# A change to a kernel

A Trainium2 kernel in raw Bass. Each change is traced through the code before it is run; then its result is given, and at the end why.

## The inputs

From the reference program:

~~~python
D_MODEL = 1024
BATCH = 1
SEQ = 1024
DEPTH = 1
N_MEM = 256
GDN_HEADS = 4
GDN_HEAD_DIM = 128
GDN_CONV = 4
GDN_CHUNK = 64
SWA_HEADS = 8
SWA_HEAD_DIM = 64
DILATED_BRANCHES = ((128, 1), (512, 4), (2048, 16))
SWA_BLOCK = 128
MEM_HEADS = 4
MEM_HEAD_DIM = D_MODEL // MEM_HEADS
D_FF = 2816
EPS = 1e-6
GDN_W = GDN_HEADS * GDN_HEAD_DIM
SWA_W = SWA_HEADS * SWA_HEAD_DIM
MIX_W = GDN_W + SWA_W
IN_SIZES = (GDN_W, GDN_W, GDN_W, GDN_W, GDN_HEADS, GDN_HEADS, SWA_W, SWA_W, SWA_W)
IN_COLS = sum(IN_SIZES)
IN_SPLITS = tuple(int(c) for c in np.cumsum(IN_SIZES)[:-1])
kernel_name = "hybrid_gdn_dilated_alibi_macaron_sandwich"
_drawn_inputs = setup_inputs
def setup_inputs(seed: int = 0) -> dict:
    key = jax.random.key(seed)
    ks = iter(jax.random.split(key, 40))
    nrm = lambda shape, fan_in: jax.random.normal(next(ks), shape, jnp.float32) * (fan_in ** -0.5)
    gain = lambda n: 1.0 + 0.05 * jax.random.normal(next(ks), (DEPTH, n), jnp.float32)
    x = jax.random.normal(next(ks), (BATCH, SEQ, D_MODEL), jnp.float32)
    mem = jax.random.normal(next(ks), (BATCH, N_MEM, D_MODEL), jnp.float32)
    a_log = jnp.log(jax.random.uniform(next(ks), (DEPTH, GDN_HEADS), jnp.float32, 1.0, 16.0))
    dt = jnp.exp(jax.random.uniform(next(ks), (DEPTH, GDN_HEADS), jnp.float32,
                                    np.log(1e-3), np.log(1e-1)))
    dt_bias = dt + jnp.log(-jnp.expm1(-dt))
    return {
        "x": x,
        "mem": mem,
        "ffn1_pre_g": gain(D_MODEL),
        "ffn1_w_gate": nrm((DEPTH, D_MODEL, D_FF), D_MODEL),
        "ffn1_w_up": nrm((DEPTH, D_MODEL, D_FF), D_MODEL),
        "ffn1_w_down": nrm((DEPTH, D_FF, D_MODEL), D_FF),
        "ffn1_post_g": gain(D_MODEL),
        "mix_pre_g": gain(D_MODEL),
        "w_in": nrm((DEPTH, D_MODEL, IN_COLS), D_MODEL),
        "gdn_conv_w": nrm((DEPTH, GDN_CONV, 3 * GDN_W), GDN_CONV),
        "gdn_a_log": a_log,
        "gdn_dt_bias": dt_bias,
        "gdn_norm_g": gain(GDN_HEAD_DIM),
        "w_out": nrm((DEPTH, MIX_W, D_MODEL), MIX_W),
        "mix_post_g": gain(D_MODEL),
        "mem_pre_g": gain(D_MODEL),
        "mem_kv_g": gain(D_MODEL),
        "mem_wq": nrm((DEPTH, D_MODEL, D_MODEL), D_MODEL),
        "mem_wk": nrm((DEPTH, D_MODEL, D_MODEL), D_MODEL),
        "mem_wv": nrm((DEPTH, D_MODEL, D_MODEL), D_MODEL),
        "mem_wo": nrm((DEPTH, D_MODEL, D_MODEL), D_MODEL),
        "mem_post_g": gain(D_MODEL),
        "ffn2_pre_g": gain(D_MODEL),
        "ffn2_w_gate": nrm((DEPTH, D_MODEL, D_FF), D_MODEL),
        "ffn2_w_up": nrm((DEPTH, D_MODEL, D_FF), D_MODEL),
        "ffn2_w_down": nrm((DEPTH, D_FF, D_MODEL), D_FF),
        "ffn2_post_g": gain(D_MODEL),
    }
def setup_inputs(seed=0):
    import zlib
    import numpy as np
    out = dict(_drawn_inputs(seed))
    spreads = {}
    factors = {'ffn2_pre_g': 2.937, 'ffn2_post_g': 4.208}
    for name, (base, spread) in spreads.items():
        noise = np.random.default_rng([zlib.crc32(name.encode()), seed]).standard_normal(out[name].shape)
        drawn = base * np.exp(spread * noise) if base else spread * noise
        out[name] = __import__('jax').numpy.asarray(drawn.astype(out[name].dtype))
    for name, factor in factors.items():
        out[name] = (out[name] * factor).astype(out[name].dtype)
    return out
~~~

## The kernel

This version passes the check below. Parts that the changes do not touch are left out, as marked.

~~~python
from contextlib import ExitStack
import math
import concourse.bass as bass
from concourse import mybir
F32 = mybir.dt.float32
F32R = mybir.dt.float32r
I32 = mybir.dt.int32
ACT = mybir.ActivationFunctionType
ALU = mybir.AluOpType
AXX = mybir.AxisListType.X
P = 128
D = 1024
# ... lines 13 to 15 left out
KT = D // P
TOK = 512
HALVES = S // TOK
TT = TOK // P
# ... lines 20 to 22 left out
EPS = 1e-6
GH, GD = 4, 128
AH, AD = 8, 64
GW = GH * GD
AB0 = 4 * GW
QB0 = AB0 + 2 * GH
LEVELS = (2, 4, 8, 16, 32, 64)
MH, MD = 4, 256
NEG = -1.0e30
FFN_STEPS = sum(CHUNKS) + len(CHUNKS) * (KT // 2)
GDN_STEPS = 2 * GW * 4 // (2 * P) // 2
ATT_STEPS = 3 * AH * AD // (2 * P)
MIX_STEPS = GDN_STEPS + 1 + ATT_STEPS + KT // 2
# ... lines 36 to 38 left out
MIX_0 = FFN1_0 + HALVES * FFN_STEPS
# ... lines 40 to 50 left out
def hybrid_layer(nc, t):
    ctx = ExitStack()
    with ctx:
        def sb(name, shape, dt=F32, scope=ctx):
            return scope.enter_context(nc.sbuf_tensor(name, shape, dt))
        def sem(name):
            return ctx.enter_context(nc.semaphore(name))
# ... lines 58 to 63 left out
        arena = sb("arena", [P, 16, 512])
        xn = arena[:, 0:8, :].rearrange("p (t c) n -> p t (c n)", t=TT)
        oT = arena[:, 8:16, :]
        ident = sb("ident", [P, P])
        ones = sb("ones", [P, P])
        tri_u = sb("tri_u", [P, P])
        tri_s = sb("tri_s", [P, P])
        m_lvl = sb("m_lvl", [P, 1 + len(LEVELS), P])
# ... lines 72 to 77 left out
        state = sb("state", [P, GH, GD])
# ... lines 79 to 83 left out
        half_pow = sb("half_pow", [P, 8])
        sm = sb("sm", [P, 24, 16])
# ... lines 86 to 91 left out
        cT, zT, kb0, vn0 = scoped([
            ("cT", [P, 12, TOK], F32), ("zT", [P, GH, TOK], F32),
# ... lines 94 to 97 left out
        kb1, vn1, qbT = cT[:, 0:4, :], cT[:, 4:8, :], cT[:, 8:12, :]
        kb = (kb0, kb1)
        vn = (vn0, vn1)
        def post_bufs(r):
            places = {1: (vn0[:, 0:2, :], vn0[:, 2:4, :], kb0[:, 0:2, :]),
                      2: (cT[:, 10:12, :], zT[:, 0:2, :], zT[:, 2:4, :]),
# ... lines 104 to 108 left out
            return arena[:, 0:8, :].rearrange("p a n -> p (a n)")[:, par * 2 * (TOK + 3):(par + 1) * 2 * (TOK + 3)].rearrange(
                "p (b n) -> p b n", b=2)
        def ptm(hd):
            return arena[:, 4 + 2 * (hd % 2):6 + 2 * (hd % 2), :]
        accp = [[ctx.enter_context(nc.psum_tensor(f"acc{a}{b}", [P, 512], F32)) for b in range(2)]
# ... lines 114 to 119 stand in the diff
            return [accp[0][0][:], accp[0][1][:]], accp[1][0][:], accp[1][1][:]
        LAST = ([FFN1_0 + (h + 1) * FFN_STEPS - 1 for h in range(HALVES)]
                + [MIX_0 + (h + 1) * MIX_STEPS - 1 for h in range(HALVES)]
                + [MEM_0 + (h + 1) * MEM_STEPS - 1 for h in range(HALVES)]
# ... lines 124 to 136 left out
        acc_free = sem("acc_free")
# ... lines 138 to 154 left out
        S_ = {n: sem(n) for n in (
            "ab_tr ab_sb ab_exp g_ok g_mm g_sb g_e g_be "
            "nat sq ssr v2 rs2 kq_n vb_ok em_x e_ok eb_ok kqt_tr kqt_sb kk a_ok t1 qk_ok u_tr u_sb "
            "as_ok lx lxs ly t_tr lu lt ks s_scl r_ok vnew vnew_sb o_mm st_ok o_ok o_sq o_ssr o_v o_rs on_ok "
            "on_tr mo_ok mx_hi mx_lo").split()}
# ... lines 160 to 165 left out
        def pairs_of(buf, s, second):
            return buf.rearrange("p (g t) -> p g t", t=2 * s)[:, :, s * second:s * second + s]
        def bc_h(v):
            return v.unsqueeze(2).to_broadcast([P, GH, P])
        def bc_m(m):
            return m.unsqueeze(1).to_broadcast([P, GH, P])
# ... lines 172 to 190 left out
        def _(sp):
            def load(p, par, blocks):
                if not isinstance(p, int) or p >= 2:
                    sp.wait_ge(w_lo_ok, p - 1)
                for dst, src in blocks:
                    sp.dma_start(dst, src).then_inc(w_landed[par], 16)
# ... lines 197 to 202 left out
            def ffn(p0, wg, wu, wd, before=None):
                f0 = 0
                for c, nf in enumerate(CHUNKS):
                    def up(p, j, par, f0=f0):
                        cs = slice((f0 + j) * P, (f0 + j + 1) * P) if isinstance(j, int) else bass.ds(j * P + f0 * P, P)
# ... lines 208 to 249 left out
        def _(pool):
# ... lines 251 to 278 left out
            def roots(ssq, rs, n0, n, own, own_n, done, scale=1.0 / D, eps=EPS):
                pool.tensor_scalar(rs[:, n0:n0 + n], ssq[:, n0:n0 + n], scale, eps, ALU.mult, ALU.add).then_inc(own, 1)
                pool.wait_ge(own, own_n)
                pool.tensor_tensor(rs[:, n0:n0 + n], rs[:, n0:n0 + n], half_pow[:, 0:n], ALU.pow).then_inc(done, 1)
# ... lines 283 to 285 left out
            def post(r):
# ... lines 287 to 289 left out
                elif r == 2:
                    pool.wait_ge(w_used, MIX_0 + MIX_STEPS - 3)
                elif r == 7:
                    pool.wait_ge(post_x, 7 * TT)
                name = ("ffn1_post_g", "mix_post_g", "mem_post_g", "ffn2_post_g")[r // 2]
                pool.dma_start(g_row, t[name][0].partition_broadcast(P)).then_inc(grow_in, 16)
                for k in range(TT):
                    n = r * TT + k
# ... lines 298 to 325 stand in the diff
                    pool.tensor_scalar(sm[:, 14, 0:4], sm[:, 14, 4:8], 1.0 / GD, EPS, ALU.mult, ALU.add).then_inc(S_["o_v"], 1)
                    pool.wait_ge(S_["o_v"], n + 1)
                    pool.tensor_tensor(sm[:, 14, 8:12], sm[:, 14, 0:4], half_pow[:, 0:4], ALU.pow).then_inc(S_["o_rs"], 1)
            def att(h):
# ... lines 330 to 332 left out
                for hd in range(AH):
# ... lines 334 to 342 left out
                    pool.tensor_scalar(bias, bias, 8.0 * 2.0 ** -(hd + 1), 0.0, ALU.mult, ALU.add).then_inc(B_["bias_i"], 1)
                    pool.wait_ge(B_["bias_i"], 3 * n + 2)
                    pool.wait_ge(B_["lm"], h + 1)
                    pool.tensor_tensor(bias, bias, arena[:, 12:14, :].rearrange("p a n -> p (a n)"), ALU.add).then_inc(B_["bias_i"], 1)
# ... lines 347 to 371 left out
        def _(pe):
# ... lines 373 to 378 left out
            def step(p, par, xh, xl, nk, n=TOK, blocks=2):
                pe.wait_ge(w_lo_ok, p + 1)
                if not isinstance(p, int) or p >= 2:
                    pe.wait_ge(acc_free, p - 1)
# ... lines 383 to 400 left out
            def post_tile(r, k):
                if k == 0:
                    pe.wait_ge(acc_free, LAST[r] + 1)
# ... lines 404 to 409 left out
            def first_down(p, nf, u0):
                par = p % 2
                pe.wait_ge(w_lo_ok, p + 1)
                pe.wait_ge(acc_free, p - 1)
# ... lines 414 to 448 left out
            def heads(buf):
                return buf.rearrange("p (h c) -> p h c", h=GH)
            def gdn(h):
                pe.wait_ge(acc_free, MIX_0 + h * MIX_STEPS + GDN_STEPS + 1)
                for l in range(TT):
                    last = pe.transpose(side[:, 0, l * 8:l * 8 + 8], arena[0:8, 15, l * P:(l + 1) * P], ident[0:8, 0:8])
                last.then_inc(S_["ab_tr"], 1)
                pe.wait_ge(S_["g_ok"], h + 1)
# ... lines 457 to 492 stand in the diff
                        m = 6 * n + v
                        pe.wait_ge(S_["as_ok"], m + 1)
                        if v:
                            pe.wait_ge(S_["lu"], m)
                        for hd in range(GH):
                            hs = slice(hd * P, (hd + 1) * P)
                            last = pe.matmul(pairs_of(side[:, 0, hs], s, 1), arena[:, 12 + v % 2, hs],
                                             pairs_of(arena[:, 10, hs], s, 1), start=True, stop=True)
                        last.then_inc(S_["lx"], 1)
                        if v:
                            for hd in range(GH):
                                hs = slice(hd * P, (hd + 1) * P)
                                last = pe.transpose(side[:, 2, hs], arena[:, 10, hs], ident[:])
                            last.then_inc(S_["t_tr"], 1)
                            pe.wait_ge(S_["lt"], 5 * n + v)
                        pe.wait_ge(S_["lxs"], m + 1)
# ... lines 509 to 541 stand in the diff
                    if l >= 2:
                        pe.wait_ge(B_["v_ok"], h * TT + l - 1)
                    else:
                        pe.wait_ge(S_["mo_ok"], (h + 1) * TT)
                    for b in range(4):
                        last = pe.transpose(side[:, l % 2, b * P:(b + 1) * P], arena[:, 8 + b, l * P:(l + 1) * P], ident[:])
# ... lines 548 to 550 left out
                def qk(u):
# ... lines 552 to 554 left out
                    rows = slice(64 * (hd % 2), 64 * (hd % 2) + 64)
# ... lines 556 to 563 left out
                def pv(u):
# ... lines 565 to 571 left out
                    for g in range(h + 1):
# ... lines 573 to 579 left out
                        if g == 0:
                            if u + 2 < len(units):
                                qk(u + 2)
                            if u >= 2:
                                pe.wait_ge(B_["o_ok"], n - 1)
# ... lines 585 to 593 left out
                pe.wait_ge(B_["o_ok"], (h + 1) * len(units))
# ... lines 595 to 602 left out
            def mem(h):
# ... lines 604 to 613 left out
                pe.wait_ge(acc_free, MEM_0 + h * MEM_STEPS + KT // 2)
# ... lines 615 to 645 left out
            for h in range(HALVES):
# ... lines 647 to 657 left out
                pe.wait_ge(acc_free, p + 1 + ATT_STEPS)
# ... lines 659 to 669 left out
            pe.wait_ge(acc_free, MEM_0)
# ... lines 671 to 697 left out
        def _(act):
# ... lines 699 to 706 left out
            def copy2(out, in_, s):
                act.activation(out, in_, ACT.Copy).then_inc(s, 1)
            def pre_a(q):
# ... lines 710 to 716 left out
                for k in range(nt):
                    src = memx[:, k, :] if q == 4 else x[:, (TT * (q % 2) if q < 4 else TT * ((q + 1) % 2)) + k, :]
                    if n0 + k:
                        act.wait_ge(pre_ssq, n0 + k)
                    act.activation(pre_junk, src, ACT.Square, accum_out=ssq_pre[:, n0 + k:n0 + k + 1]).then_inc(pre_ssq, 1)
# ... lines 722 to 729 left out
            def post_tile(r, k):
# ... lines 731 to 734 left out
                act.activation(post_bufs(r)[2], side[:, 2 * (k % 2):2 * (k % 2) + 2, :].rearrange("p a n -> p (a n)"),
                               ACT.Square, accum_out=ssq_post[:, n:n + 1]).then_inc(post_ssq, 1)
            def ffn(p0, r_prev, q_next):
                for c, nf in enumerate(CHUNKS):
                    def up(p, j, par):
                        prep(p + 1, 1 - par)
                        act.wait_ge(w_used, p + 1)
                        act.activation(sg[:, par, :], accp[par][0][:], ACT.Silu).then_inc(act_evac, 1)
                        act.wait_ge(acc_free, p + 1)
                        dst = act_hi[:, j, :] if isinstance(j, int) else act_hi[:, bass.ds(j, 1), :].rearrange("p a n -> p (a n)")
                        act.activation(dst, prod[:, par, :], ACT.Copy).then_inc(act_hi_ok, 1)
                    def down(p, j, par):
                        prep(p + 1, 1 - par)
                        if c == 0:
                            act.wait_ge(w_used, p + 1)
                            dst = oT[:, 2 * j, :] if isinstance(j, int) else oT[:, bass.ds(j * 2, 1), :].rearrange("p a n -> p (a n)")
                            act.activation(dst, accp[par][0][:], ACT.Copy).then_inc(act_evac, 1)
# ... lines 752 to 770 left out
            def plain(p0, n, dst, cols=TOK, r_prev=None, q_next=None):
                def body(p, j, par):
# ... lines 773 to 775 left out
                    act.activation(d, accp[par][0][:, 0:cols], ACT.Copy).then_inc(act_evac, 1)
# ... lines 777 to 785 left out
            def mix_in(h):
                p0 = MIX_0 + h * MIX_STEPS
                for j in range(6):
# ... lines 789 to 794 left out
                    act.activation(raw[:, 1, 3:3 + TOK], accp[par][1][:], ACT.Copy).then_inc(act_evac, 1)
                    act.wait_ge(conv_ok, n + 1)
                    act.activation(cT[:, 2 * j:2 * j + 2, :], yconv, ACT.Silu).then_inc(conv_silu, 1)
                    if j < TT:
                        post_tile(1 + h, j)
                for j in range(2):
# ... lines 801 to 804 left out
                    act.activation(zT[:, 2 * j, :], accp[par][0][:], ACT.Silu)
                    act.activation(zT[:, 2 * j + 1, :], accp[par][1][:], ACT.Silu).then_inc(act_evac, 1)
                p = p0 + GDN_STEPS
                prep(p + 1, 1 - p % 2)
                act.wait_ge(w_used, p + 1)
                act.activation(arena[0:8, 14, :], accp[p % 2][0][0:8, :], ACT.Copy).then_inc(act_evac, 1)
            def gdn(h):
                act.wait_ge(S_["ab_tr"], h + 1)
                act.activation(sm[:, 16:18, :].rearrange("p a n -> p (a n)"), side[:, 0, 0:32], ACT.Copy).then_inc(S_["ab_sb"], 1)
                act.wait_ge(S_["ab_exp"], 2 * h + 1)
                act.activation(sm[:, 3, :], sm[:, 3, :], ACT.Exp)
                act.activation(sm[:, 2, :], sm[:, 2, :], ACT.Exp).then_inc(S_["ab_exp"], 1)
                act.wait_ge(S_["g_e"], 2 * h + 1)
# ... lines 818 to 845 stand in the diff
                for l in range(TT):
                    act.wait_ge(B_["vt"], h * TT + l + 1)
                    copy2(vn[h][:, l, :], side[:, l % 2, :], B_["v_ok"])
                n_units = AH * TT
                def exp(u):
# ... lines 851 to 854 left out
                    act.activation(pb[:, 0:nk * P], pb[:, 0:nk * P], ACT.Exp, bias=sm[:, 19, n % 2:n % 2 + 1], scale=AD ** -0.5,
# ... lines 856 to 871 left out
            def mem(h):
# ... lines 873 to 879 left out
                for u in range(n_units):
# ... lines 881 to 887 left out
                    if i == TT - 1:
                        for d in range(2):
                            o = h * 8 + 2 * hd + d
                            act.wait_ge(M_["pv"], o + 1)
                            act.activation(h_hi[:, 2 * hd + d, :], accp[d][0][:], ACT.Copy).then_inc(M_["hi"], 1)
# ... lines 893 to 908 left out
            act.activation(neg_a[:], neg_a[:], ACT.Exp).then_inc(neg_rdy, 1)
# ... lines 910 to 939 left out
        def _(dve):
            n_seq = [0]
            def link(ins):
                n_seq[0] += 1
                ins.then_inc(dve_seq, 1)
                dve.wait_ge(dve_seq, n_seq[0])
            def prep(p, par):
# ... lines 947 to 949 left out
                dve.tensor_tensor(w_lo[:, par].rearrange("p b k n -> p (b k n)"),
                                  w_raw[:, par].rearrange("p b k n -> p (b k n)"),
                                  w_hi[:, par].bitcast(F32).rearrange("p b k n -> p (b k n)"),
                                  ALU.subtract).then_inc(w_lo_ok, 1)
            def lo_of(out, src, hi, s):
                dve.tensor_tensor(out, src, hi.bitcast(F32), ALU.subtract).then_inc(s, 1)
            def pre_a(q):
# ... lines 957 to 960 left out
                for k in range(nt):
                    src = memx[:, k, :] if q == 4 else x[:, (TT * (q % 2) if q < 4 else TT * ((q + 1) % 2)) + k, :]
                    dve.tensor_scalar(xn[:, k, :], src, rs_pre[:, n0 + k:n0 + k + 1], None, ALU.mult).then_inc(pre_xn, 1)
            def pre_k(q, k):
                w = PRE_TILES[q] * P
                dve.wait_ge(pre_hi, q * KT + k + 1)
                dve.scalar_tensor_tensor(out=h_lo[:, k, 0:w], in0=side[:, k % 2, 0:w], scalar=g_pre[:, PRE_GAIN[q], k:k + 1],
                                         in1=h_hi[:, k, 0:w].bitcast(F32), op0=ALU.mult, op1=ALU.subtract).then_inc(pre_lo, 1)
# ... lines 969 to 971 left out
            def post_tile(r, k):
# ... lines 973 to 981 left out
                dve.scalar_tensor_tensor(out=xt, in0=post_tmp, scalar=0.5 if r // 2 in (0, 3) else 1.0, in1=xt,
                                         op0=ALU.mult, op1=ALU.add).then_inc(post_x, 1)
            def ffn(p0, skip, h, u0, r_prev, q_next):
                for c, nf in enumerate(CHUNKS):
                    sk = ffn_skip(skip, h, c)
                    def up(p, j, par):
                        prep(p + 1, 1 - par)
                        dve.wait_ge(act_evac, p + (1 - sk))
                        dve.tensor_tensor(prod[:, par, :], accp[par][1][:], sg[:, par, :], ALU.mult).then_inc(acc_free, 1)
# ... lines 991 to 993 left out
                        dve.tensor_tensor(dst, prod[:, par, :], hi.bitcast(F32), ALU.subtract).then_inc(act_lo_ok, 1)
                    def down(p, j, par):
# ... lines 996 to 999 left out
                        if c == 0:
                            dve.wait_ge(act_evac, p + (1 - sk))
                            dve.tensor_copy(ot(1), accp[par][1][:]).then_inc(acc_free, 1)
                        else:
                            dve.tensor_tensor(ot(0), accp[par][0][:], ot(0), ALU.add)
                            dve.tensor_tensor(ot(1), accp[par][1][:], ot(1), ALU.add).then_inc(acc_free, 1)
# ... lines 1006 to 1026 left out
            def plain(p0, n, dst, cols=TOK, r_prev=None, q_next=None):
                def body(p, j, par):
# ... lines 1029 to 1031 left out
                    dve.tensor_copy(d, accp[par][1][:, 0:cols]).then_inc(acc_free, 1)
# ... lines 1033 to 1041 left out
            def mix_in(h):
                p0 = MIX_0 + h * MIX_STEPS
                for j in range(6):
# ... lines 1045 to 1053 left out
                    dve.tensor_copy(carry[:, ct, :], raw[:, :, TOK:TOK + 3]).then_inc(acc_free, 1)
                    dve.wait_ge(acc_free, p + 1)
# ... lines 1056 to 1070 left out
                for j in range(2):
# ... lines 1072 to 1074 left out
                    dve.tensor_scalar(zT[:, 2 * j:2 * j + 2, :], zT[:, 2 * j:2 * j + 2, :], ngain[:], None, ALU.mult).then_inc(acc_free, 1)
# ... lines 1076 to 1078 left out
                dve.tensor_copy(arena[0:8, 15, :], arena[0:8, 14, :]).then_inc(acc_free, 1)
            def hv(i):
                return arena[:, i, :].rearrange("p (h c) -> p h c", h=GH)
            def sv(b):
                return side[:, b, :].rearrange("p (h c) -> p h c", h=GH)
            def gdn(h):
# ... lines 1085 to 1088 left out
                g, be, eb, u = sm[:, 0, :], sm[:, 1, :], sm[:, 2, :], sm[:, 3, :]
# ... lines 1090 to 1095 left out
                link(dve.tensor_scalar(eb, eb, 1.0, None, ALU.add))
                link(dve.reciprocal(be, eb))
                link(dve.tensor_scalar(q, u, 2.0, None, ALU.add))
                link(dve.reciprocal(z2, q))
                link(dve.tensor_tensor(z, u, z2, ALU.mult))
                link(dve.tensor_tensor(z2, z, z, ALU.mult))
                link(dve.tensor_scalar(q, z2, 1.0 / 15, None, ALU.mult))
                for odd in (13, 11, 9, 7, 5, 3):
                    link(dve.scalar_tensor_tensor(out=q, in0=q, scalar=1.0 / odd, in1=z2, op0=ALU.add, op1=ALU.mult))
                link(dve.scalar_tensor_tensor(out=q, in0=q, scalar=1.0, in1=z, op0=ALU.add, op1=ALU.mult))
                link(dve.tensor_scalar(xx, xx, 0.0, None, ALU.max))
                link(dve.scalar_tensor_tensor(out=q, in0=q, scalar=2.0, in1=xx, op0=ALU.mult, op1=ALU.add))
                dve.wait_ge(neg_rdy, 1)
                link(dve.tensor_tensor(c4(q), c4(q), nab, ALU.mult))
                dve.tensor_scalar(g, q, -1.0, None, ALU.mult).then_inc(S_["g_ok"], 1)
                dve.wait_ge(S_["g_mm"], h + 1)
                link(dve.tensor_copy(sm[:, 7, :], side[:, 1, 0:16]))
                link(dve.tensor_copy(sm[:, 8, :], side[:, 2, 0:16]))
# ... lines 1114 to 1143 stand in the diff
                        u_s = pairs_of(arena[:, 10, :], s, 1)
                        dve.tensor_tensor(u_s, u_s, pairs_of(side[:, 1, :], s, 1), ALU.subtract).then_inc(S_["lu"], 1)
# ... lines 1146 to 1163 stand in the diff
                dd = arena[:, 0:2, :].rearrange("p a n -> p (a n)")
                m4 = arena[:, 2:4, :].rearrange("p a n -> p (a n)")
                m16 = arena[:, 4:6, :].rearrange("p a n -> p (a n)")
                lm = arena[:, 12:14, :].rearrange("p a n -> p (a n)")
                di = dd.bitcast(I32)
                ti = lm.bitcast(I32)
                if part == 1:
                    link(dve.scalar_tensor_tensor(out=m4, in0=di, scalar=0.0, in1=m4, op0=ALU.is_ge, op1=ALU.mult))
                    link(dve.tensor_scalar(lm, m4, 2.0, 8 * math.log(2.0), ALU.is_ge, ALU.mult))
                    link(dve.tensor_scalar(m16, m4, 3.0, 8 * math.log(1.5), ALU.is_ge, ALU.mult))
                    link(dve.tensor_tensor(lm, lm, m16, ALU.add))
                    link(dve.tensor_scalar(m4, m4, 1.0, NEG, ALU.is_lt, ALU.mult))
                    dve.tensor_tensor(lm, lm, m4, ALU.add).then_inc(B_["lm"], 1)
                    return
                dve.wait_ge(B_["di"], h + 1)
                link(dve.tensor_scalar(ti, di, 3, None, ALU.bitwise_and))
                link(dve.tensor_scalar(m4, ti, 0.0, None, ALU.is_equal))
                link(dve.tensor_scalar(ti, di, 15, None, ALU.bitwise_and))
                link(dve.tensor_scalar(m16, ti, 0.0, None, ALU.is_equal))
                link(dve.scalar_tensor_tensor(out=m4, in0=di, scalar=512.0, in1=m4, op0=ALU.is_le, op1=ALU.mult))
                link(dve.tensor_tensor(m4, m4, m16, ALU.add))
                link(dve.scalar_tensor_tensor(out=m4, in0=di, scalar=128.0, in1=m4, op0=ALU.is_le, op1=ALU.add))
            def att(h):
                n_units = AH * TT
                dve.wait_ge(S_["o_sq"], (h + 1) * TT)
# ... lines 1189 to 1213 left out
                def fin(u):
# ... lines 1215 to 1219 left out
                    dve.tensor_scalar(onat[:, i, hd * AD:(hd + 1) * AD], bank(n)[2][:, 0:AD], sm[:, 22, n % 4:n % 4 + 1],
                                      None, ALU.mult).then_inc(B_["o_ok"], 1)
# ... lines 1222 to 1304 left out
~~~

## The check

Each version is built for the chip and then run in the instruction-level simulator with its race detector on. The run must end, and the outputs must be finite and agree with the reference within bounds. A version can fail by a data race, a semaphore race, a deadlock, NaN or inf, wrong values, a read of memory that it has not written, or a refusal by the build. The simulator fills memory that was never written with NaN and refuses most reads of bytes that still belong to an earlier tile. The race detector takes semaphore waits and drains, with what follows from them, as order. Queue order serves between TensorE's matmuls and transposes, except in the row-tile case below; on another engine it does not order a compute instruction's write after an earlier compute instruction's read, whatever the distance. It also counts as data races, when nothing orders them, two engines on one PSUM bank and 32-partition quadrant, reads included; two matmuls from different row tiles of one tiling mode into one bank and quadrant; and two Pool instructions in which different Q7 cores both read or both write the same 16 partitions, the cores being counted from each operand's start partition. A wait on an engine's compute instruction covers its earlier compute instructions. Most reads of SBUF or PSUM bytes last written under another tensor's name are refused, padding included.

## Change 1, to the kernel above

~~~diff
--- before.py
+++ after.py
@@ -114,6 +114,19 @@
                 for a in range(2)]
         side = ctx.enter_context(nc.psum_tensor("side", [P, 4, 512], F32))
         pre_junk = side[:, 2:4, :].rearrange("p a n -> p (a n)")
+        def front_bank(b):
+            return accp[b // 2][b % 2]
+        def chunk_of(l, b):
+            return cT[:, b * GH:(b + 1) * GH, l * P:(l + 1) * P]
+        QN, KN, DECAY, T_, U_, AU = 0, 1, 4, 9, 10, 11
+        A_S = (12, 13)
+        R_, VNEW = 14, 15
+        def a_of(n):
+            return (5, 7)[n % 2]
+        def qk_of(n):
+            return (6, 8)[n % 2]
+        def kd_of(n):
+            return (3, 2)[n % 2]
         def bank(n):
             if n % 2:
                 return [side[:, 0, :], side[:, 1, :]], side[:, 2, :], side[:, 3, :]
@@ -298,28 +311,42 @@
                     pool.wait_ge(post_ssq, n + 1)
                     roots(ssq_post, rs_post, n, 1, post_v, n + 1, post_rs)
             def gdn(h):
+                def front(l, stage):
+                    n = h * TT + l
+                    E, Eb, Eu, kn, kd = (arena[:, i, :].rearrange("p (h c) -> p h c", h=GH)
+                                         for i in (DECAY, a_of(n), qk_of(n), KN, kd_of(n)))
+                    if stage == 1:
+                        pool.wait_ge(S_["ssr"], 2 * n + 2)
+                        pool.tensor_scalar(sm[:, 12, 0:4], sm[:, 10, 0:4], float(GD), EPS * GD, ALU.mult, ALU.add).then_inc(S_["v2"], 1)
+                        pool.tensor_scalar(sm[:, 12, 4:8], sm[:, 10, 4:8], 1.0, EPS, ALU.mult, ALU.add).then_inc(S_["v2"], 1)
+                        pool.wait_ge(S_["v2"], 2 * n + 2)
+                        pool.tensor_tensor(sm[:, 13, 0:8], sm[:, 12, 0:8], half_pow[:, 0:8], ALU.pow).then_inc(S_["rs2"], 1)
+                    elif stage == 3:
+                        pool.wait_ge(S_["e_ok"], n + 1)
+                        pool.tensor_tensor(Eb, E, bc_m(tri_s[:]), ALU.mult).then_inc(S_["eb_ok"], 1)
+                        pool.tensor_tensor(Eu, E, bc_m(tri_u[:]), ALU.mult).then_inc(S_["eb_ok"], 1)
+                        pool.wait_ge(S_["eb_ok"], 4 * n + 1)
+                        pool.tensor_tensor(Eb, Eb, bc_h(sm[:, 1, l * 4:l * 4 + 4]), ALU.mult).then_inc(S_["eb_ok"], 1)
+                    elif stage == 4:
+                        pool.wait_ge(S_["kq_n"], 2 * n + 2)
+                        pool.tensor_tensor(kd, kn, bc_h(sm[:, 6, l * 4:l * 4 + 4]), ALU.mult).then_inc(S_["eb_ok"], 1)
+                for stage in range(len(LEVELS)):
+                    front(0, stage)
                 for l in range(TT):
                     n = h * TT + l
-                    pool.wait_ge(S_["ssr"], 2 * n + 2)
-                    pool.tensor_scalar(sm[:, 12, 0:4], sm[:, 10, 0:4], float(GD), EPS * GD, ALU.mult, ALU.add).then_inc(S_["v2"], 1)
-                    pool.tensor_scalar(sm[:, 12, 4:8], sm[:, 10, 4:8], 1.0, EPS, ALU.mult, ALU.add).then_inc(S_["v2"], 1)
-                    pool.wait_ge(S_["v2"], 2 * n + 2)
-                    pool.tensor_tensor(sm[:, 13, 0:8], sm[:, 12, 0:8], half_pow[:, 0:8], ALU.pow).then_inc(S_["rs2"], 1)
-                    E, Eb, Eu, kn, kd = (arena[:, i, :].rearrange("p (h c) -> p h c", h=GH) for i in (4, 5, 6, 1, 3))
-                    pool.wait_ge(S_["e_ok"], n + 1)
-                    pool.tensor_tensor(Eb, E, bc_m(tri_s[:]), ALU.mult).then_inc(S_["eb_ok"], 1)
-                    pool.tensor_tensor(Eu, E, bc_m(tri_u[:]), ALU.mult).then_inc(S_["eb_ok"], 1)
-                    pool.wait_ge(S_["eb_ok"], 4 * n + 1)
-                    pool.tensor_tensor(Eb, Eb, bc_h(sm[:, 1, l * 4:l * 4 + 4]), ALU.mult).then_inc(S_["eb_ok"], 1)
-                    pool.wait_ge(S_["kq_n"], 2 * n + 2)
-                    pool.tensor_tensor(kd, kn, bc_h(sm[:, 6, l * 4:l * 4 + 4]), ALU.mult).then_inc(S_["eb_ok"], 1)
-                    A = arena[:, 5, :].rearrange("p (h c) -> p h c", h=GH)
+                    def block_of_a(v):
+                        pool.tensor_tensor(arena[:, A_S[v % 2], :].rearrange("p (h c) -> p h c", h=GH),
+                                           arena[:, a_of(n), :].rearrange("p (h c) -> p h c", h=GH),
+                                           bc_m(m_lvl[:, v + 1, :]), ALU.mult).then_inc(S_["as_ok"], 1)
                     pool.wait_ge(S_["a_ok"], n + 1)
+                    block_of_a(0)
+                    block_of_a(1)
                     for v in range(len(LEVELS)):
-                        if v >= 2:
-                            pool.wait_ge(S_["lx"], 6 * n + v - 1)
-                        pool.tensor_tensor(arena[:, 12 + v % 2, :].rearrange("p (h c) -> p h c", h=GH), A,
-                                           bc_m(m_lvl[:, v + 1, :]), ALU.mult).then_inc(S_["as_ok"], 1)
+                        if v + 2 < len(LEVELS):
+                            pool.wait_ge(S_["lx"], 6 * n + v + 1)
+                            block_of_a(v + 2)
+                        if l + 1 < TT:
+                            front(l + 1, v)
                     pool.wait_ge(S_["ks"], n + 1)
                     pool.tensor_tensor(state[:], state[:], bc_h(sm[:, 5, l * 4:l * 4 + 4]), ALU.mult).then_inc(S_["s_scl"], 1)
                     pool.wait_ge(S_["o_ssr"], n + 1)
@@ -457,36 +484,46 @@
                 pe.matmul(side[:, 1, 0:16], tri_u[:], sm[:, 0, :], start=True, stop=True)
                 pe.matmul(side[:, 2, 0:16], ones[:], sm[:, 0, :], start=True, stop=True).then_inc(S_["g_mm"], 1)
                 pe.wait_ge(S_["g_be"], h + 1)
+                def front(l, stage):
+                    n = h * TT + l
+                    if stage == 0:
+                        if l:
+                            pe.wait_ge(S_["qk_ok"], n)
+                        for b in range(3):
+                            for hd in range(GH):
+                                pe.transpose(front_bank(b)[:, hd * P:(hd + 1) * P], chunk_of(l, b)[:, hd, :], ident[:])
+                        pe.wait_ge(S_["g_sb"], n + 1)
+                        for hd in range(GH):
+                            last = pe.matmul(front_bank(3)[:, hd * P:(hd + 1) * P], arena[:, QN, hd * P:(hd + 1) * P], tri_u[:],
+                                             start=True, stop=True)
+                        last.then_inc(S_["nat"], 1)
+                    elif stage == 3:
+                        pe.wait_ge(S_["kq_n"], 2 * n + 2)
+                        for b, src in ((0, KN), (1, QN)):
+                            for hd in range(GH):
+                                last = pe.transpose(front_bank(b)[:, hd * P:(hd + 1) * P], arena[:, src, hd * P:(hd + 1) * P], ident[:])
+                        last.then_inc(S_["kqt_tr"], 1)
+                    elif stage == 4:
+                        pe.wait_ge(S_["kqt_sb"], 2 * n + 2)
+                        pe.wait_ge(S_["vb_ok"], n + 1)
+                        pe.wait_ge(S_["em_x"], n + 1)
+                        kT, qT = chunk_of(l, 1), chunk_of(l, 0)
+                        for hd in range(GH):
+                            hs = slice(hd * P, (hd + 1) * P)
+                            pe.matmul(front_bank(2)[:, hs], kT[:, hd, :], kT[:, hd, :], start=True, stop=True)
+                            last = pe.matmul(front_bank(3)[:, hs], kT[:, hd, :], qT[:, hd, :], start=True, stop=True)
+                        last.then_inc(S_["kk"], 1)
+                pe.wait_ge(acc_free, MIX_0 + h * MIX_STEPS + GDN_STEPS + 1)
+                for stage in range(len(LEVELS)):
+                    front(0, stage)
                 for l in range(TT):
                     n = h * TT + l
-                    cs = slice(l * P, (l + 1) * P)
-                    if n and l:
+                    if l:
                         pe.wait_ge(S_["mo_ok"], n)
-                    for b in range(3):
-                        for hd in range(GH):
-                            pe.transpose(side[:, b, hd * P:(hd + 1) * P], cT[:, b * GH + hd, cs], ident[:])
-                    pe.wait_ge(S_["g_sb"], n + 1)
-                    for hd in range(GH):
-                        last = pe.matmul(side[:, 3, hd * P:(hd + 1) * P], arena[:, 11, hd * P:(hd + 1) * P], tri_u[:],
-                                         start=True, stop=True)
-                    last.then_inc(S_["nat"], 1)
-                    pe.wait_ge(S_["kq_n"], 2 * n + 2)
-                    for b, src in ((0, 1), (1, 0)):
-                        for hd in range(GH):
-                            last = pe.transpose(side[:, b, hd * P:(hd + 1) * P], arena[:, src, hd * P:(hd + 1) * P], ident[:])
-                    last.then_inc(S_["kqt_tr"], 1)
-                    pe.wait_ge(S_["kqt_sb"], 2 * n + 2)
-                    pe.wait_ge(S_["vb_ok"], n + 1)
-                    pe.wait_ge(S_["em_x"], n + 1)
-                    for hd in range(GH):
-                        hs = slice(hd * P, (hd + 1) * P)
-                        pe.matmul(side[:, 2, hs], arena[:, 7, hs], arena[:, 7, hs], start=True, stop=True)
-                        last = pe.matmul(side[:, 3, hs], arena[:, 7, hs], arena[:, 8, hs], start=True, stop=True)
-                    last.then_inc(S_["kk"], 1)
                     pe.wait_ge(S_["t1"], n + 1)
                     for hd in range(GH):
                         hs = slice(hd * P, (hd + 1) * P)
-                        last = pe.transpose(side[:, 0, hs], arena[:, 9, hs], ident[:])
+                        last = pe.transpose(side[:, 0, hs], arena[:, T_, hs], ident[:])
                     last.then_inc(S_["u_tr"], 1)
                     pe.wait_ge(S_["u_sb"], n + 1)
                     for v, s in enumerate(LEVELS):
@@ -509,33 +546,35 @@
                         for hd in range(GH):
                             hs = slice(hd * P, (hd + 1) * P)
                             last = pe.matmul(pairs_of(side[:, 1, hs], s, 1), arena[:, 9, hs],
-                                             pairs_of(arena[:, 11, hs], s, 1), start=True, stop=True)
+                                             pairs_of(arena[:, AU, hs], s, 1), start=True, stop=True)
                         last.then_inc(S_["ly"], 1)
+                        if l + 1 < TT:
+                            front(l + 1, v)
                     pe.wait_ge(S_["lu"], 6 * n + 6)
                     pe.wait_ge(S_["qk_ok"], n + 1)
                     if n:
                         pe.wait_ge(S_["st_ok"], n)
                     for hd in range(GH):
                         hs = slice(hd * P, (hd + 1) * P)
-                        pe.matmul(side[:, 0, hs], arena[:, 7, hs], state[:, hd, :], start=True, stop=True)
-                        last = pe.matmul(side[:, 3, hs], arena[:, 8, hs], state[:, hd, :], start=True, stop=True)
+                        pe.matmul(side[:, 0, hs], chunk_of(l, 1)[:, hd, :], state[:, hd, :], start=True, stop=True)
+                        last = pe.matmul(side[:, 3, hs], chunk_of(l, 0)[:, hd, :], state[:, hd, :], start=True, stop=True)
                     last.then_inc(S_["ks"], 1)
                     pe.wait_ge(S_["r_ok"], n + 1)
                     for hd in range(GH):
                         hs = slice(hd * P, (hd + 1) * P)
-                        last = pe.matmul(side[:, 1, hs], arena[:, 10, hs], arena[:, 14, hs], start=True, stop=True)
+                        last = pe.matmul(side[:, 1, hs], arena[:, U_, hs], arena[:, R_, hs], start=True, stop=True)
                     last.then_inc(S_["vnew"], 1)
                     pe.wait_ge(S_["vnew_sb"], n + 1)
                     pe.wait_ge(S_["eb_ok"], 4 * n + 4)
                     for hd in range(GH):
                         hs = slice(hd * P, (hd + 1) * P)
-                        pe.matmul(side[:, 0, hs], arena[:, 3, hs], arena[:, 15, hs], start=True, stop=True)
-                        last = pe.matmul(side[:, 2, hs], arena[:, 6, hs], arena[:, 15, hs], start=True, stop=True)
+                        pe.matmul(side[:, 0, hs], arena[:, kd_of(n), hs], arena[:, VNEW, hs], start=True, stop=True)
+                        last = pe.matmul(side[:, 2, hs], arena[:, qk_of(n), hs], arena[:, VNEW, hs], start=True, stop=True)
                     last.then_inc(S_["o_mm"], 1)
                     pe.wait_ge(S_["on_ok"], n + 1)
                     for hd in range(GH):
                         hs = slice(hd * P, (hd + 1) * P)
-                        last = pe.transpose(side[:, 1, hs], arena[:, 2, hs], ident[:])
+                        last = pe.transpose(side[:, 1, hs], arena[:, R_, hs], ident[:])
                     last.then_inc(S_["on_tr"], 1)
             def att(h):
                 for l in range(TT):
@@ -818,28 +857,37 @@
                 act.activation(sm[:, 4, :], sm[:, 7, :], ACT.Exp)
                 act.activation(sm[:, 5, :], sm[:, 8, :], ACT.Exp)
                 act.activation(sm[:, 6, :], sm[:, 9, :], ACT.Exp).then_inc(S_["g_e"], 1)
+                def front(l, stage):
+                    n = h * TT + l
+                    if stage == 1:
+                        act.wait_ge(S_["nat"], n + 1)
+                        act.activation(arena[:, DECAY, :], front_bank(0)[:], ACT.Square).then_inc(S_["sq"], 1)
+                        act.activation(arena[:, a_of(n), :], front_bank(1)[:], ACT.Square).then_inc(S_["sq"], 1)
+                    elif stage == 2:
+                        act.wait_ge(S_["em_x"], n + 1)
+                        act.activation(arena[:, DECAY, :], arena[:, qk_of(n), :], ACT.Exp).then_inc(S_["e_ok"], 1)
+                    elif stage == 3:
+                        act.wait_ge(S_["kqt_tr"], n + 1)
+                        copy2(chunk_of(l, 1), front_bank(0)[:].rearrange("p (h c) -> p h c", h=GH), S_["kqt_sb"])
+                        copy2(chunk_of(l, 0), front_bank(1)[:].rearrange("p (h c) -> p h c", h=GH), S_["kqt_sb"])
+                for stage in range(len(LEVELS)):
+                    front(0, stage)
                 for l in range(TT):
                     n = h * TT + l
-                    act.wait_ge(S_["nat"], n + 1)
-                    act.activation(arena[:, 4, :], side[:, 0, :], ACT.Square).then_inc(S_["sq"], 1)
-                    act.activation(arena[:, 5, :], side[:, 1, :], ACT.Square).then_inc(S_["sq"], 1)
-                    act.wait_ge(S_["em_x"], n + 1)
-                    act.activation(arena[:, 4, :], arena[:, 12, :], ACT.Exp).then_inc(S_["e_ok"], 1)
-                    act.wait_ge(S_["kqt_tr"], n + 1)
-                    copy2(arena[:, 7, :], side[:, 0, :], S_["kqt_sb"])
-                    copy2(arena[:, 8, :], side[:, 1, :], S_["kqt_sb"])
                     act.wait_ge(S_["u_tr"], n + 1)
-                    copy2(arena[:, 10, :], side[:, 0, :], S_["u_sb"])
+                    copy2(arena[:, U_, :], side[:, 0, :], S_["u_sb"])
                     for v, s in enumerate(LEVELS):
                         m = 6 * n + v
                         act.wait_ge(S_["lx"], m + 1)
                         if v == 0 and n:
                             act.wait_ge(S_["ly"], m)
-                        copy2(pairs_of(arena[:, 11, :], s, 1), pairs_of(side[:, 0, :], s, 1), S_["lxs"])
+                        copy2(pairs_of(arena[:, AU, :], s, 1), pairs_of(side[:, 0, :], s, 1), S_["lxs"])
+                        if l + 1 < TT:
+                            front(l + 1, v)
                     act.wait_ge(S_["vnew"], n + 1)
-                    copy2(arena[:, 15, :], side[:, 1, :], S_["vnew_sb"])
+                    copy2(arena[:, VNEW, :], side[:, 1, :], S_["vnew_sb"])
                     act.wait_ge(S_["o_ok"], n + 1)
-                    act.activation(arena[:, 4, :], arena[:, 0, :], ACT.Square).then_inc(S_["o_sq"], 1)
+                    act.activation(arena[:, VNEW, :], arena[:, T_, :], ACT.Square).then_inc(S_["o_sq"], 1)
             def att(h):
                 act.wait_ge(S_["mo_ok"], (h + 1) * TT)
                 act.activation(h_hi[:, 0:4, :], zT[:], ACT.Copy).then_inc(S_["mx_hi"], 1)
@@ -1114,30 +1162,41 @@
                 dve.tensor_tensor(sm[:, 9, :], sm[:, 8, :], sm[:, 7, :], ALU.subtract).then_inc(S_["g_e"], 1)
                 dve.wait_ge(S_["g_e"], 2 * h + 2)
                 dve.tensor_tensor(sm[:, 15, :], sm[:, 4, :], be, ALU.mult).then_inc(S_["g_be"], 1)
+                def fv(b):
+                    return front_bank(b)[:].rearrange("p (h c) -> p h c", h=GH)
+                def front(l, stage):
+                    n = h * TT + l
+                    cs = slice(l * 4, l * 4 + 4)
+                    if stage == 0:
+                        dve.tensor_copy(hv(QN), bc_h(g[:, cs])).then_inc(S_["g_sb"], 1)
+                    elif stage == 1:
+                        dve.wait_ge(S_["sq"], 2 * n + 1)
+                        dve.tensor_reduce(sm[:, 10, 0:4], hv(DECAY), AXX, ALU.add).then_inc(S_["ssr"], 1)
+                        dve.wait_ge(S_["sq"], 2 * n + 2)
+                        dve.tensor_reduce(sm[:, 10, 4:8], hv(a_of(n)), AXX, ALU.add).then_inc(S_["ssr"], 1)
+                    elif stage == 2:
+                        ex = arena[:, qk_of(n), :]
+                        link(dve.tensor_tensor(hv(qk_of(n)), fv(3), bc_h(sm[:, 7, cs]), ALU.subtract))
+                        dve.scalar_tensor_tensor(out=ex, in0=ex, scalar=-1.0, in1=ex,
+                                                 op0=ALU.mult, op1=ALU.min).then_inc(S_["em_x"], 1)
+                        dve.tensor_tensor(chunk_of(l, 2), fv(2), bc_h(be[:, cs]), ALU.mult).then_inc(S_["vb_ok"], 1)
+                    elif stage == 3:
+                        dve.wait_ge(S_["rs2"], n + 1)
+                        dve.tensor_tensor(hv(QN), fv(0), bc_h(sm[:, 13, 0:4]), ALU.mult).then_inc(S_["kq_n"], 1)
+                        dve.tensor_tensor(hv(KN), fv(1), bc_h(sm[:, 13, 4:8]), ALU.mult).then_inc(S_["kq_n"], 1)
+                    elif stage == 5:
+                        dve.wait_ge(S_["kk"], n + 1)
+                        dve.wait_ge(S_["eb_ok"], 4 * n + 3)
+                        dve.tensor_tensor(hv(a_of(n)), fv(2), hv(a_of(n)), ALU.mult).then_inc(S_["a_ok"], 1)
+                        dve.tensor_tensor(hv(qk_of(n)), fv(3), hv(qk_of(n)), ALU.mult).then_inc(S_["qk_ok"], 1)
+                for stage in range(len(LEVELS)):
+                    front(0, stage)
                 for l in range(TT):
                     n = h * TT + l
                     cs = slice(l * 4, l * 4 + 4)
-                    if l:
-                        dve.wait_ge(S_["ly"], 6 * n)
-                    dve.tensor_copy(hv(11), bc_h(g[:, cs])).then_inc(S_["g_sb"], 1)
-                    dve.wait_ge(S_["sq"], 2 * n + 1)
-                    dve.tensor_reduce(sm[:, 10, 0:4], hv(4), AXX, ALU.add).then_inc(S_["ssr"], 1)
-                    dve.wait_ge(S_["sq"], 2 * n + 2)
-                    dve.tensor_reduce(sm[:, 10, 4:8], hv(5), AXX, ALU.add).then_inc(S_["ssr"], 1)
-                    link(dve.tensor_tensor(hv(12), sv(3), bc_h(sm[:, 7, cs]), ALU.subtract))
-                    dve.scalar_tensor_tensor(out=arena[:, 12, :], in0=arena[:, 12, :], scalar=-1.0, in1=arena[:, 12, :],
-                                             op0=ALU.mult, op1=ALU.min).then_inc(S_["em_x"], 1)
-                    dve.tensor_tensor(hv(2), sv(2), bc_h(be[:, cs]), ALU.mult).then_inc(S_["vb_ok"], 1)
-                    dve.wait_ge(S_["rs2"], n + 1)
-                    dve.tensor_tensor(hv(0), sv(0), bc_h(sm[:, 13, 0:4]), ALU.mult).then_inc(S_["kq_n"], 1)
-                    dve.tensor_tensor(hv(1), sv(1), bc_h(sm[:, 13, 4:8]), ALU.mult).then_inc(S_["kq_n"], 1)
-                    dve.wait_ge(S_["kk"], n + 1)
-                    dve.wait_ge(S_["eb_ok"], 4 * n + 3)
-                    dve.tensor_tensor(hv(5), sv(2), hv(5), ALU.mult).then_inc(S_["a_ok"], 1)
-                    dve.tensor_tensor(hv(6), sv(3), hv(6), ALU.mult).then_inc(S_["qk_ok"], 1)
                     dve.wait_ge(S_["a_ok"], n + 1)
-                    link(dve.tensor_tensor(hv(9), hv(5), bc_m(m_lvl[:, 0, :]), ALU.mult))
-                    dve.tensor_tensor(hv(9), bc_m(ident[:]), hv(9), ALU.subtract).then_inc(S_["t1"], 1)
+                    link(dve.tensor_tensor(hv(T_), hv(a_of(n)), bc_m(m_lvl[:, 0, :]), ALU.mult))
+                    dve.tensor_tensor(hv(T_), bc_m(ident[:]), hv(T_), ALU.subtract).then_inc(S_["t1"], 1)
                     for v, s in enumerate(LEVELS):
                         m = 6 * n + v
                         dve.wait_ge(S_["ly"], m + 1)
@@ -1146,18 +1205,20 @@
                         if v < len(LEVELS) - 1:
                             dve.wait_ge(S_["t_tr"], 5 * n + v + 1)
                             dve.tensor_copy(pairs_of(arena[:, 9, :], s, 0), pairs_of(side[:, 2, :], s, 0)).then_inc(S_["lt"], 1)
+                        if l + 1 < TT:
+                            front(l + 1, v)
                     dve.wait_ge(S_["ks"], n + 1)
-                    link(dve.tensor_tensor(hv(14), sv(0), bc_h(sm[:, 15, cs]), ALU.mult))
-                    dve.tensor_tensor(hv(14), hv(2), hv(14), ALU.subtract).then_inc(S_["r_ok"], 1)
-                    link(dve.tensor_tensor(hv(0), sv(3), bc_h(sm[:, 4, cs]), ALU.mult))
+                    link(dve.tensor_tensor(hv(R_), sv(0), bc_h(sm[:, 15, cs]), ALU.mult))
+                    dve.tensor_tensor(hv(R_), chunk_of(l, 2), hv(R_), ALU.subtract).then_inc(S_["r_ok"], 1)
+                    link(dve.tensor_tensor(hv(T_), sv(3), bc_h(sm[:, 4, cs]), ALU.mult))
                     dve.wait_ge(S_["o_mm"], n + 1)
                     dve.wait_ge(S_["s_scl"], n + 1)
                     dve.tensor_tensor(state[:], state[:], sv(0), ALU.add).then_inc(S_["st_ok"], 1)
-                    dve.tensor_tensor(hv(0), hv(0), sv(2), ALU.add).then_inc(S_["o_ok"], 1)
+                    dve.tensor_tensor(hv(T_), hv(T_), sv(2), ALU.add).then_inc(S_["o_ok"], 1)
                     dve.wait_ge(S_["o_sq"], n + 1)
-                    dve.tensor_reduce(sm[:, 14, 4:8], hv(4), AXX, ALU.add).then_inc(S_["o_ssr"], 1)
+                    dve.tensor_reduce(sm[:, 14, 4:8], hv(VNEW), AXX, ALU.add).then_inc(S_["o_ssr"], 1)
                     dve.wait_ge(S_["o_rs"], n + 1)
-                    dve.tensor_tensor(hv(2), hv(0), bc_h(sm[:, 14, 8:12]), ALU.mult).then_inc(S_["on_ok"], 1)
+                    dve.tensor_tensor(hv(R_), hv(T_), bc_h(sm[:, 14, 8:12]), ALU.mult).then_inc(S_["on_ok"], 1)
                     dve.wait_ge(S_["on_tr"], n + 1)
                     dve.tensor_tensor(zT[:, :, l * P:(l + 1) * P], sv(1), zT[:, :, l * P:(l + 1) * P], ALU.mult).then_inc(S_["mo_ok"], 1)
             def log_counts(h, part):
~~~

### Trace

1. Hunks in order.
 - Hunk 1 adds `front_bank` (the four `accp` banks), `chunk_of` (128-column pieces of `cT`) and the arena slot names. `a_of` alternates 5/7, `qk_of` 6/8 and `kd_of` 3/2.
 - Hunk 2 (Pool) splits chunk work into `front(l, stage)`. All stages run for chunk 0, then `front(l + 1, v)` runs inside the level loop. `block_of_a` fills slots 12/13 two levels ahead.
 - Hunk 3 (PE) moves transposes and the kk/qk matmuls to `front_bank`, stages 0, 3 and 4. The wait on `acc_free` is repeated.
 - Hunk 4 (PE) calls `front(l + 1, v)` after each `ly`. Operands move to `chunk_of`, `kd_of`, `qk_of` and slot 14.
 - Hunk 5 (ACT) has stages 1, 2 and 3, called after each `lxs`. The output square goes to slot 15.
 - Hunk 6 (DVE) has stages 0, 1, 2, 3 and 5. `g` is broadcast into slot 0 rather than 11.
 - Hunk 7 (DVE) calls `front(l + 1, v)` at the end of each level. The tail uses slots 14 and 9.

2. Chunk 0, h=0, n=0: does the prologue finish?
 - DVE stage 0 raises `g_sb` to 1.
 - PE stage 0 skips `qk_ok` because `l` is 0. It transposes into banks 0 to 2, passes `g_sb` >= 1, writes bank 3 and raises `nat` to 1.
 - ACT stage 1 passes `nat` >= 1 and raises `sq` to 2. DVE stage 1 raises `ssr` to 2. Pool stage 1 raises `v2` to 2, then `rs2` to 1.
 - DVE stage 2 raises `em_x` and `vb_ok` to 1. ACT stage 2 raises `e_ok` to 1.
 - DVE stage 3 passes `rs2` >= 1 and raises `kq_n` to 2. Pool stages 3 and 4 bring `eb_ok` to 4.
 - PE stage 3 raises `kqt_tr`, and ACT stage 3 brings `kqt_sb` to 2. PE stage 4 raises `kk` to 1, and DVE stage 5 raises `a_ok` and `qk_ok` to 1.
 The prologue completes on every engine.

3. Are the prologue's buffers ordered?
 - Slot 0 holds broadcast g for PE's bank 3 matmul. DVE rewrites it in stage 3, after `sq` >= 2, which follows `nat`.
 - `chunk_of(0, 2)` is overwritten by DVE after the same `sq` wait, so PE's transposes of it are done.
 - `chunk_of(0, 1)` and `chunk_of(0, 0)` are written by ACT after `kqt_tr`, also past the transposes.
 - Slot 4 changes from square to exp after `em_x`. The intervening `link` on DVE has waited past the reduce.
 - Slot 6 is rewritten by Pool after `e_ok`, when ACT has read it.
 - PE rewrites banks 2 and 3 in stage 4. `vb_ok` and `em_x` cover DVE's reads of them.
 - Banks 0 and 1 are rewritten in stage 3 after `kq_n` = 2, which follows `sq`, so both readers have finished.
 No unordered pair appears here. The older users of the `accp` banks are covered by `pe.wait_ge(acc_free, MIX_0 + h * MIX_STEPS + GDN_STEPS + 1)`.

4. Operand legality: PE writes only PSUM, and Pool's operands are all `arena`, `sm` or `state`, so Pool touches no PSUM. Each `front_bank` matmul output of 128 fp32 columns stays inside one 2 KiB bank.

5. Chunk 0's level loop, v=0 (m=0), on PE. DVE has raised `t1`, PE raises `u_tr`, and ACT raises `u_sb`. Pool issues `block_of_a(0)` and `block_of_a(1)`, so `as_ok` reaches 2. PE passes `as_ok` >= 1 and raises `lx` to 1. The transposes under `if v:` are skipped, so `t_tr` stays 0. ACT raises `lxs` to 1, PE passes it, and PE raises `ly` to 1. Next on PE comes `front(l + 1, v)`, which is `front(1, 0)`.

6. PE in `front(1, 0)`: n inside is 1. `pe.wait_ge(S_["qk_ok"], n)` needs 1 and passes by step 2. Twelve transposes are issued. Then `pe.wait_ge(S_["g_sb"], n + 1)` needs 2, while the value is 1. Who supplies the second increment? The only writer printed is DVE's stage 0, `dve.tensor_copy(hv(QN), bc_h(g[:, cs])).then_inc(S_["g_sb"], 1)`. For chunk 1 it is reached through DVE's `front(1, 0)` at the end of its level 0.

7. DVE at level 0: `dve.wait_ge(S_["ly"], m + 1)` needs 1 and passes. The subtraction raises `lu` to 1. Since v=0 is below 5, `dve.wait_ge(S_["t_tr"], 5 * n + v + 1)` follows and needs 1. Only after that and the slot 9 copy does `front(l + 1, v)` begin. Does anything raise `t_tr` to 1 beforehand? Its only increment is `last.then_inc(S_["t_tr"], 1)` under PE's `if v:`, first executed at v=1. In PE's stream that is behind `front(1, 0)`, which is held at `g_sb` >= 2.

8. The cycle is therefore:
 - PE waits for `g_sb` = 2, which only DVE can raise, after its `t_tr` wait.
 - DVE waits for `t_tr` = 1, which only PE can raise, after its `g_sb` wait.
 Is there slack from a different count? `t_tr` gains five per chunk and is 0 at n=0. `g_sb` gains one per chunk, and the prologue ran only for l=0, so it is 1. No slack exists. Engine streams are in order, so neither wait is bypassed. The TensorE reorder window that the Trainium skill describes pulls only weight loads ahead and does not move a transpose past a semaphore wait.

9. Could ACT or Pool break the cycle? ACT at level 0 calls `front(1, 0)`, which has no stage 0 body, then waits for `lx` >= 2. Pool passes `lx` >= 1, issues `block_of_a(2)`, and waits for `lx` >= 2 at v=1. Neither touches `g_sb` or `t_tr`, and both end up blocked.

10. The remaining places, briefly. Had the loop gone on, DVE's wait for `kk` would order the slot 0 rewrite behind PE's reads of QN. The tail's `R_` write at slot 14 precedes `vnew`, and its later rewrite follows `o_rs`, so PE has finished reading by then. The alternating `a_of`, `qk_of` and `kd_of` slots separate adjacent chunks. Lines left out of the kernel hold the rest of `mix_in`, but the two waits and two increments of the cycle are all printed.

11. Weighing: step 8 gives a cycle certain on every schedule, in the first half, at chunk 0 level 0. The accesses traced before it showed no race, unwritten read or illegal operand. The forecast is that the run stops there, with PE at `g_sb` and DVE at `t_tr`.

Verdict before the run: it deadlocks (chance of passing: 3 in 100).

### Result

The version deadlocked.

~~~text
DeadlockException: Deadlock detected!
simulate(): machine quiescent with 57 timeline(s) still parked — deadlock:
  core 0 I-12984: parked on SemWait { wait: SyncWait { sync_type: semaphore, id: 158, ant_name: Some("lx"), wait_mode: sem_ge_imm, wait_value: Some(2), wait_reg: None }, receive_overhead_ns: 8 }
  core 0 I-1546: parked on SemWait { wait: SyncWait { sync_type: semaphore, id: 158, ant_name: Some("lx"), wait_mode: sem_ge_imm, wait_value: Some(2), wait_reg: None }, receive_overhead_ns: 35 }
[cut]
~~~

## Trying a fix

Step 8 names the fault. The shown `lx` >= 2 waits of I-12984 and I-1546 fit step 9's ACT and Pool; the message is cut before others. DVE's `front` must precede its `t_tr` wait, which also frees PE's stage 3 wait on `kq_n`, the same slip.

~~~diff
--- before.py
+++ after.py
@@ -1203,9 +1203,9 @@
                         u_s = pairs_of(arena[:, 10, :], s, 1)
                         dve.tensor_tensor(u_s, u_s, pairs_of(side[:, 1, :], s, 1), ALU.subtract).then_inc(S_["lu"], 1)
+                        if l + 1 < TT:
+                            front(l + 1, v)
                         if v < len(LEVELS) - 1:
                             dve.wait_ge(S_["t_tr"], 5 * n + v + 1)
                             dve.tensor_copy(pairs_of(arena[:, 9, :], s, 0), pairs_of(side[:, 2, :], s, 0)).then_inc(S_["lt"], 1)
-                        if l + 1 < TT:
-                            front(l + 1, v)
                     dve.wait_ge(S_["ks"], n + 1)
                     link(dve.tensor_tensor(hv(R_), sv(0), bc_h(sm[:, 15, cs]), ALU.mult))
~~~

DVE now raises `g_sb` and `kq_n` once `ly` of the same level arrives, and PE raises `ly` before its `front`. Stages 1, 3 and 5 wait on work that needs no later `lt`, so no new cycle appears. The moved writes rely on `ly`, `sq`, `rs2` and `kk`, not `t_tr`. The remaining risk is a hidden race between the new slots and left-out attention lines; it looks small. Chance of passing: 83 in 100.

The patched version passed the check.

The pass confirms that one move on VectorE ends both waits, though the simulator, not a chip, ran it. It cures the fault and keeps the weaving. Only stages 0 and 3 needed the earlier call; stages 1 and 2 moved with it, so the `lt` copy now queues behind their waits too, which gives up some freedom there. The forecast's worry about left-out attention lines was a guess, and no race appeared.

## Why change 1 failed

The deciding rule is that each engine meets its waits in program order, so an increment that lies behind a wait in an engine's stream cannot help to satisfy that wait. Before the change, a chunk's `g_sb` and `kq_n` were raised ahead of its level loop, and so ahead of every `t_tr` wait of that chunk. A chip would hang too; the Trainium skill's page on debugging hangs names unsatisfiable semaphore waits as a cause.

The trace in hindsight. The forecast of a deadlock was right. Steps 6 to 8 decided it, and step 9 correctly placed ScalarE and Pool.

Step 4 is false in "Pool's operands are all `arena`, `sm` or `state`": Pool also reads `tri_s`, `tri_u`, `m_lvl` and `half_pow`, all SBUF tensors.

The trace stopped its wait analysis at level 0 and missed the second cycle, at level 3: TensorE's stage 3 needs `kq_n`, which stood behind a `t_tr` that TensorE issues at v=4. The patched version has neither cycle. What step 3 says of the older `accp` users leaned partly on left-out lines, and the pass of the patched version shows no fault there in the simulator.

To carry over. When next-chunk stages are woven into a level loop on several engines, check for each stage that its producer's call comes before any wait that the consumer can satisfy, directly or through other engines, only after it has passed its own wait on that producer; repeat this for every stage, not just the first that blocks.
